# A change to a kernel

A Trainium2 kernel in Tile. Each change is traced through the code before it is run; then its result is given, and at the end why.

## The inputs

From the reference program:

~~~python
D_MODEL = 1024
BATCH = 1
SEQ = 256
DEPTH = 2
GRID_W = 64
CTX_LEN = 256
EPS = 1e-6
N_HEADS = 8
HEAD_DIM = 64
V_DIM = 2 * HEAD_DIM
QK_W = N_HEADS * 2 * HEAD_DIM
ATTN_W = N_HEADS * V_DIM
ROPE_HALF = HEAD_DIM // 2
ROPE_BASE = 10000.0
Q_BLOCK = 128
POOL_SIZES = (2, 4, 8, 16)
N_POOL_GROUPS = 4
POOL_W = D_MODEL
POOL_G = POOL_W // N_POOL_GROUPS
CONV_W = D_MODEL
CONV_K = 3
N_BRANCH = 3
N_MOD = 6
N_KEYS = 128
N_EXPERTS = N_KEYS * N_KEYS
PEER_HEADS = 8
PEER_TOPK = 16
PEER_QDIM = 256
PEER_HALF = PEER_QDIM // 2
PEER_CHUNK = 128
Q_OFF = 0
K_OFF = Q_OFF + QK_W
V_OFF = K_OFF + QK_W
POOL_OFF = V_OFF + ATTN_W
CIN_OFF = POOL_OFF + POOL_W
CB_OFF = CIN_OFF + CONV_W
CC_OFF = CB_OFF + CONV_W
GATE_OFF = CC_OFF + CONV_W
IN_W = GATE_OFF + N_BRANCH * D_MODEL
PLE_DIM = 256
MIX_WIDTH = D_MODEL
RET_HEAD_DIM = 128
RET_HEADS = (MIX_WIDTH // 2) // RET_HEAD_DIM
RET_WIDTH = RET_HEADS * RET_HEAD_DIM
MOBA_HEAD_DIM = 128
MOBA_WIDTH = MOBA_HEADS * MOBA_HEAD_DIM
def setup_inputs(seed=0):
    out = dict(first_inputs(seed))
    for name, value in second_inputs(seed + 1).items():
        if name != "x":
            out[name + "_2"] = value
    return out
def setup_inputs(seed=0):
    import zlib
    import numpy as np
    out = dict(_drawn_inputs(seed))
    spreads = {}
    factors = {'q_norm_g': 5.734,
     'k_norm_g': 5.631,
     'lam_vecs': 2.861,
     'attn_norm_g': 4.069,
     'pool_scale': 3.441,
     'norm_g_2': 2.954,
     'ret_norm_g_2': 6.261,
     'q_norm_g_2': 8.0,
     'k_norm_g_2': 8.0,
     'ple_norm_g_2': 15.82}
    for name, (base, spread) in spreads.items():
        noise = np.random.default_rng([zlib.crc32(name.encode()), seed]).standard_normal(out[name].shape)
        drawn = base * np.exp(spread * noise) if base else spread * noise
        out[name] = __import__('jax').numpy.asarray(drawn.astype(out[name].dtype))
    for name, factor in factors.items():
        out[name] = (out[name] * factor).astype(out[name].dtype)
    return out
~~~

## The kernel

This version passes the check below. Parts that the changes do not touch are left out, as marked.

~~~python
import math
from contextlib import ExitStack, contextmanager
from itertools import chain, islice
import numpy as np
import concourse.bass as bass
import concourse.tile as tile
from concourse import mybir
from concourse.masks import make_identity
F32 = mybir.dt.float32
F32R = mybir.dt.float32r
F16 = mybir.dt.float16
I32 = mybir.dt.int32
# ... lines 13 to 16 left out
PSUM = bass.MemoryType.PSUM
DRAM = bass.MemoryType.DRAM
P = 128
D = 1024
KD = 8
# ... lines 22 to 24 left out
NH = 8
# ... lines 26 to 47 left out
def _layout(a):
# ... lines 49 to 74 left out
    for l in range(DEPTH):
# ... lines 76 to 79 left out
        conv = np.stack([ch(cin), ch(cb), ch(cv)], axis=1).reshape(24, P, 1024)
        wide = np.stack([_narrow(k), _narrow(q), _narrow(v)], axis=1).reshape(12, P, 2048)
        co = np.stack([ch(g2), ch(a["conv_out_w"][l])], axis=1).reshape(16, P, 1024)
        mix = np.concatenate([np.stack([ch(g1), ch(pool)], axis=1).reshape(16, P, 1024), ch(g0)], axis=0)
        pw = np.stack([_chunks(a["pool_w"][l, g]) for g in range(4)], axis=0).reshape(8, P, 256)
        pw = pw.transpose(1, 0, 2).reshape(1, P, 2048)
        o[f"wa{l}"] = np.concatenate([
            _pairs(conv), _pairs(co), wide, pw, _pairs(mix), _pairs(ch(a["w_out"][l])),
            _pairs(ch(a["peer_wq"][l]))], axis=0)
        o[f"keys{l}"] = a["peer_keys"][l].transpose(3, 0, 1, 2).reshape(P, 16 * P)
# ... lines 90 to 97 left out
        wp = _chunks(a["w_ple_2"][l]).transpose(1, 0, 2).reshape(1, P, 2048)
        o[f"wb{l}"] = np.concatenate([
            wp, wide, _pairs(zs), _pairs(ch(a["w_out_2"][l])), _pairs(ch(a["w_ple_gate_2"][l]))], axis=0)
        o[f"p{l}"] = a["p_2"][l, 0].T.reshape(2, P, 256).transpose(1, 0, 2)
    starts = np.concatenate([[0], np.cumsum(SPANS)[:-1]])
    sel = np.stack([starts, np.diff(starts, prepend=0), np.arange(TOPK)])
# ... lines 104 to 106 left out
    ang = np.concatenate([(i // 64).astype(f)[:, None] * inv, (i % 64).astype(f)[:, None] * inv], axis=1)
    r1 = np.stack([np.cos(ang), np.sin(ang)], axis=1).astype(f)
    o["rope1"] = r1.reshape(2, P, 64).transpose(1, 0, 2)
    inv = (10000.0 ** (-np.arange(64, dtype=f) / 64)).astype(f)
    ang = i.astype(f)[:, None] * inv
    r2 = np.stack([np.cos(ang), np.sin(ang)], axis=1).astype(f)
    o["rope2"] = r2.reshape(2, P, 128).transpose(1, 0, 2)
    ic = np.zeros((4, 256), f)
    for g, wn in enumerate(POOL_SIZES):
        lo = wn // 2
        ic[g] = 1.0 / (np.clip(i + wn - lo, 0, 256) - np.clip(i - lo, 0, 256))
# ... lines 118 to 129 left out
    return {k: np.ascontiguousarray(v, dtype=f) for k, v in o.items()}
def weaver(main, n, fill, m):
    done = 0.0
    fill = iter(fill)
    for i, _ in enumerate(islice(main, n)):
        yield 0
        while done * n < (i + 1) * m:
            size = next(fill, None)
            if size is None:
                break
            done += size
            yield size
    yield from fill
def weave(main, n, fill, m):
    for _ in weaver(main, n, fill, m):
        pass
class Prog:
# ... lines 147 to 157 stand in the diff
    def wload(self, src, kind="u"):
        nc = self.nc
        raw = self.wp.tile([P, 2048], F32, tag="wraw", name="wraw", bufs=self.nraw)
        nc.sync.dma_start(raw, src)
        n = self.nunit[kind]
        out = []
        for j in range(2):
            r = raw[:, j * 1024:(j + 1) * 1024]
            hi = self.wq[kind].tile([P, 1024], F32R, tag=kind + "hi", name=kind + "hi", bufs=n)
            lo = self.wq[kind].tile([P, 1024], F32R, tag=kind + "lo", name=kind + "lo", bufs=n)
            nc.scalar.activation(hi, r, AF.Copy)
# ... lines 169 to 174 stand in the diff
    def piece(self, name, n):
        return self.ready.pop((name, n), None) or self.wload(self.g[name][n])
    def units(self, name, first, count):
        for n in range(count):
            yield from self.piece(name, first + n)
    def mm3(self, ps, terms):
        nc = self.nc
        n = len(terms)
        for i, (lh, ll, rh, rl) in enumerate(terms):
            nc.tensor.matmul(ps, lh, rh, start=(i == 0), stop=False)
            nc.tensor.matmul(ps, lh, rl, start=False, stop=False)
            nc.tensor.matmul(ps, ll, rh, start=False, stop=(i == n - 1))
    def chunk_mm(self, unit, xh, xl, t0, t1, nk=KD, koff=0):
        ps = self.pm.tile([P, 512], F32, tag="mm", name="ps_mm")
        wh, wl = unit
        o = ps[:, :t1 - t0]
        self.mm3(o, [(wh[:, k * P:(k + 1) * P], wl[:, k * P:(k + 1) * P],
                      xh[:, koff + k, t0:t1], xl[:, koff + k, t0:t1]) for k in range(nk)])
        return o
    def chunks_mm(self, units, xh, xl, t0, t1, ks=range(KD), pss=None):
        pss = pss or [self.pm.tile([P, 512], F32, tag="mm", name="ps_mm") for _ in units]
        for n, k in enumerate(ks):
            for ps, (wh, wl) in zip(pss, units):
# ... lines 198 to 201 left out
    def split(self, hi, lo, src, dve=False):
        nc = self.nc
        if dve:
            nc.vector.tensor_copy(hi, src)
        else:
            nc.scalar.activation(hi, src, AF.Copy)
        nc.vector.tensor_tensor(lo, src, hi.bitcast(F32), op=ALU.subtract)
    def sumsq(self, T):
        return {"T": T, "acc": None, "last": []}
    def sumsq_add(self, st, src, k, gather="pool"):
        nc, T = self.nc, st["T"]
        gather = {"pool": nc.gpsimd, "dve": nc.vector, None: None}[gather]
        sq = self.sp.tile([P, 512], F32, tag="t2k", name="sq")
        nc.scalar.activation(sq[:, :T], src, AF.Square)
        if gather is None:
            st["last"].append(sq)
# ... lines 218 to 225 left out
        eng.tensor_tensor(st["acc"][:, :T], st["acc"][:, :T], sq[:, :T], op=ALU.add)
    def rstd(self, st, pool=None):
        nc, T = self.nc, st["T"]
        nt = T // P
        if pool:
            src, tag, bufs = pool
            new = lambda shape, t, nm: src.tile(shape, F32, tag=tag, name=nm, bufs=bufs)
        else:
            new = lambda shape, t, nm: self.pn.tile(shape, F32, tag=t, name=nm)
        r = self.tp.tile([P, 4], F32, tag="s8", name="rst")
        n = len(st["last"])
        if n == 1:
            ps = new([P, 4], "ss0", "ps_ss")
            pss = [ps[:, tt:tt + 1] for tt in range(nt)]
        else:
            pss = [new([P, 4], f"ss{tt}", "ps_ss")[:, 0:1] for tt in range(nt)]
        for i, sq in enumerate(st["last"]):
            for tt in range(nt):
                nc.tensor.matmul(pss[tt], sq[:, tt * P:(tt + 1) * P], self.mean, start=(i == 0), stop=(i == n - 1))
        if n == 1:
            nc.vector.tensor_scalar(r[:, :nt], ps[:, :nt], EPS, None, op0=ALU.add)
        else:
            for tt in range(nt):
                nc.vector.tensor_scalar(r[:, tt:tt + 1], pss[tt], EPS, None, op0=ALU.add)
        nc.gpsimd.tensor_tensor(r[:, :nt], r[:, :nt], self.mhalf[:, :nt], op=ALU.pow)
        y = new([P, 512], "y", "ps_y")
        for tt in range(nt):
            nc.tensor.matmul(y[:, tt * P:(tt + 1) * P], r[:, tt:tt + 1].to_broadcast([P, P]), self.ident, start=True, stop=True)
        return y[:, :T]
    def norm_split(self, h, st, scale, shift, segs, pool=None, out=None, first=0):
        nc = self.nc
        y = self.rstd(st, pool)
        xh, xl = out or [self.xp.tile([P, KD, 512], F32R, tag=nm, name=nm) for nm in ("xh", "xl")]
        for k in range(KD):
            n1 = self.sp.tile([P, 512], F32, tag="t2k", name="n1")
            for s, t0, t1 in segs:
                t = slice(t0, t1)
                yt = y[:, t0 - first:t1 - first]
                if scale is None:
# ... lines 265 to 277 left out
        xh = self.xp.tile([P, KD, 512], F32R, tag="xh", name="xh")
        xl = self.xp.tile([P, KD, 512], F32R, tag="xl", name="xl")
# ... lines 280 to 289 left out
    def normps(self, bufs=1):
        with self.tc.tile_pool(name="pn", bufs=bufs, space=PSUM, reuse_waits="tile") as self.pn:
# ... lines 292 to 296 left out
    def consts(self, tmp, first):
        nc, g, cp = self.nc, self.g, self.cp
        def load(name, shape, pool=cp):
# ... lines 300 to 306 left out
        self.ident = cp.tile([P, P], F32, name="ident", tag="ident")
# ... lines 308 to 325 left out
        nc.scalar.activation(self.sc, cc, AF.Tanh, scale=0.5)
# ... lines 327 to 330 left out
        self.half = {}
        for l in range(DEPTH):
            hc = cp.tile([P, 24], F32, name=f"hconv{l}", tag=f"hconv{l}")
            nc.vector.tensor_scalar(hc, self.col["conv", l], 0.5, None, op0=ALU.mult)
            self.half["conv", l] = hc
            hp = cp.tile([P, 8], F32, name=f"hpsc{l}", tag=f"hpsc{l}")
# ... lines 337 to 340 left out
            nc.vector.tensor_scalar(ha, self.col["ang", l], 0.5 * (1.0 - lam_init), None, op0=ALU.mult)
# ... lines 342 to 351 left out
            for i in range(2):
                nc.vector.tensor_tensor(t[:, :64], lv[:, 128 * i:128 * i + 64], lv[:, 128 * i + 64:128 * i + 128], op=ALU.mult)
                nc.vector.tensor_reduce(dots[:, i:i + 1], t[:, :64], axis=AX.X, op=ALU.add)
            nc.scalar.activation(dots, dots, AF.Exp)
            lam = cp.tile([P, 1], F32, name=f"lam{l}", tag=f"lam{l}")
            nc.vector.tensor_scalar(lam, dots[:, 0:1], dots[:, 1:2], lam_init, op0=ALU.subtract, op1=ALU.add)
            self.half["lam", l] = lam
    def ropes(self, l, mp):
# ... lines 360 to 365 left out
        for i, nm in enumerate("qk"):
            gr = self.gain[nm] = rows[:, i * 64:(i + 1) * 64]
            c_ = mp.tile([P, 2, 64], F32, tag=f"rc{nm}", name=f"rc{nm}")
            s_ = mp.tile([P, 2, 64], F32, tag=f"rs{nm}", name=f"rs{nm}")
            bc = lambda ap: ap[:, None, :].to_broadcast([P, 2, 32])
# ... lines 371 to 375 left out
            self.rope[nm] = c_, s_
    def modulation(self, l, pairs, raws=None, pool=None, bufs=3):
        nc, g = self.nc, self.g
        for m2 in pairs:
            ps = self.pm.tile([P, 512], F32, tag="mm", name="ps_mod")
            for k in range(KD):
                src = g["wmod"][l, m2 * KD + k]
                if raws:
                    raw = raws.pop(0)
                elif pool:
                    raw = pool.tile([P, 2048], F32, tag="mraw", name="mraw", bufs=bufs)
                    nc.sync.dma_start(raw, src)
                else:
                    raw = self.wp.tile([P, 2048], F32, tag="wraw", name="wraw_m", bufs=self.nraw)
                    nc.sync.dma_start(raw, src)
                for c in range(4):
                    nc.tensor.matmul(ps[32 * c:32 * c + 32, :], self.sc[:, k, :], raw[:, c * 512:(c + 1) * 512],
                                     start=(k == 0), stop=(k == KD - 1), tile_position=(0, 32 * c))
                if k < KD - 1:
                    yield 0.18
            sb = self.sp.tile([P, 512], F32, tag="t2k", name="modsb")
            nc.scalar.activation(sb, ps, AF.Copy)
# ... lines 398 to 401 left out
            for m in (2 * m2, 2 * m2 + 1):
                mod = self.mod[:, l, m]
                b = self.col["bmod", l][:, m * 8:(m + 1) * 8]
                nc.vector.tensor_tensor(mod.rearrange("p (i j) s -> p i j s", i=2), pp[:, :, m % 2].rearrange("p j i s -> p i j s"),
                                        b.rearrange("p (i j) -> p i j", i=2)[:, :, :, None].to_broadcast([P, 2, 4, 2]), op=ALU.add)
                if m in (1, 4):
                    gn = self.col["n1" if m == 1 else "n2", l]
                    nc.vector.tensor_scalar(mod, mod, 1.0, None, op0=ALU.add)
                    nc.vector.tensor_tensor(mod, mod, gn[:, :, None].to_broadcast([P, KD, 2]), op=ALU.mult)
            yield 0.3
    def conv(self, l, xh, xl, yh, yl, mp, T):
        nc, g = self.nc, self.g
        ns = T // 256
        w = g[f"wa{l}"]
        tap = self.half["conv", l]
        it = self.units(f"wa{l}", 0, 12)
        for c in range(8):
            if c == 0:
                pin, pb, pc = [ps[:, :T] for ps in self.chunks_mm([next(it) for _ in range(3)], xh, xl, 0, T)]
            else:
                pin = self.chunk_mm(next(it), xh, xl, 0, T)
                yield 1
                pb = self.chunk_mm(next(it), xh, xl, 0, T)
                yield 1
                pc = self.chunk_mm(next(it), xh, xl, 0, T)
            cs = self.sp.tile([P, 512], F32, tag="t2k", name="cs")
            nc.scalar.activation(cs[:, :T], pc, AF.Copy)
            u = mp.tile([P, ns, 258], F32, tag="upad", name="upad", bufs=1)
            nc.gpsimd.memset(u[:, :ns, 0:1], 0.0)
            nc.gpsimd.memset(u[:, :ns, 257:258], 0.0)
            v3 = lambda ap: ap.rearrange("p (s t) -> p s t", s=ns)
            nc.vector.tensor_tensor(u[:, :ns, 1:257], v3(cs[:, :T]), v3(pin), op=ALU.mult)
            y = self.sp.tile([P, 512], F32, tag="t2k", name="yc")
            yv = v3(y[:, :T])
            nc.vector.tensor_scalar(yv, u[:, :ns, 0:256], tap[:, c:c + 1], None, op0=ALU.mult)
            for i in (1, 2):
                nc.vector.scalar_tensor_tensor(yv, u[:, :ns, i:i + 256], tap[:, i * 8 + c:i * 8 + c + 1], yv,
                                               op0=ALU.mult, op1=ALU.add)
# ... lines 440 to 446 stand in the diff
            pg = self.chunk_mm(next(it), xh, xl, 0, T)
            th = self.sp.tile([P, 512], F32, tag="t2k", name="th2")
# ... lines 449 to 456 stand in the diff
            pss = [self.pm.tile([P, 512], F32, tag="mm", name="ps_wide") for tt in tts]
            for k in range(KD):
                wh, wl = parts[k // 2]
                s = slice((k % 2) * 512, (k % 2 + 1) * 512)
                for tt, ps in zip(tts, pss):
                    t = slice(tt * P, (tt + 1) * P)
                    for i, (a, b) in enumerate(((xh, wh), (xh, wl), (xl, wh))):
                        self.nc.tensor.matmul(ps, a[:, k, t], b[:, s], start=(k == 0 and i == 0), stop=(k == KD - 1 and i == 2))
            yield from zip(tts, pss)
            return
        for tt in tts:
            ps = self.pm.tile([P, 512], F32, tag="mm", name="ps_wide")
            terms = []
            for k in range(KD):
                wh, wl = parts[k // 2]
                s = slice((k % 2) * 512, (k % 2 + 1) * 512)
                terms.append((xh[:, k, tt * P:(tt + 1) * P], xl[:, k, tt * P:(tt + 1) * P], wh[:, s], wl[:, s]))
            self.mm3(ps, terms)
            yield tt, ps
    def qk_head(self, l, nm, ps, t2):
        nc = self.nc
        sq = self.sp.tile([P, 512], F32, tag="t2k", name="qsq")
        nc.scalar.activation(sq, ps, AF.Square)
        ss = self.tp.tile([P, 8], F32, tag="s8", name="qss")
        nc.vector.tensor_reduce(ss, sq.rearrange("p (a b) -> p a b", b=64), axis=AX.X, op=ALU.add)
        rs = self.tp.tile([P, 8], F32, tag="s8", name="qrs")
        self.small_rstd(rs, ss, 64, 8)
        xr = self.sp.tile([P, 512], F32, tag="t2k", name="qxr")
        v3 = lambda ap: ap.rearrange("p (a b) -> p a b", b=64)
        v4 = lambda ap: ap.rearrange("p (t a b) -> p t a b", t=2, b=64)
        nc.vector.tensor_tensor(v3(xr), v3(ps), rs[:, :, None].to_broadcast([P, 8, 64]), op=ALU.mult)
        if t2 >= 1:
            gr = self.gain[nm]
            nc.gpsimd.tensor_tensor(v3(xr), v3(xr), gr[:, None, :].to_broadcast([P, 8, 64]), op=ALU.mult)
            return xr
        o = self.sp.tile([P, 512], F32, tag="t2k", name="qo")
        tm = self.sp.tile([P, 512], F32, tag="t2k", name="qtm")
        c_, s_ = self.rope[nm]
        nc.gpsimd.tensor_tensor(v4(o), v4(xr), c_[:, :, None, :].to_broadcast([P, 2, 4, 64]), op=ALU.mult)
        for a in range(2):
            nc.vector.tensor_tensor(v4(tm)[:, :, :, 32 * a:32 * a + 32], v4(xr)[:, :, :, 32 - 32 * a:64 - 32 * a],
                                    s_[:, :, None, 32 * a:32 * a + 32].to_broadcast([P, 2, 4, 32]), op=ALU.mult)
        nc.vector.tensor_tensor(o, o, tm, op=ALU.add)
        return o
    def narrow_mm(self, piece, xh, xl, t2):
        ps = self.pm.tile([P, 512], F32, tag="mm", name="ps_nar")
        for j in range(2):
            t = slice((2 * t2 + j) * P, (2 * t2 + j + 1) * P)
            terms = []
            for k in range(KD):
                wh, wl = piece[k // 4]
                s = slice((k % 4) * 256, (k % 4 + 1) * 256)
                terms.append((xh[:, k, t], xl[:, k, t], wh[:, s], wl[:, s]))
            self.mm3(ps[:, j * 256:(j + 1) * 256], terms)
        return ps
# ... lines 512 to 548 stand in the diff
        lam = self.half["lam", l]
# ... lines 550 to 566 stand in the diff
            mx = self.tp.tile([P, 2], F32, tag="s2", name="mx")
# ... lines 568 to 574 stand in the diff
                ei = self.sp.tile([P, 512], F32, tag="t2k", name="ei")
                nc.scalar.activation(ei[:, :nk], ss[i][:, :nk], AF.Exp, bias=mx[:, i:i + 1], scale=scale, accum_out=sm[:, i:i + 1])
                e.append(ei)
            nc.vector.reciprocal(sm, sm)
            nc.vector.tensor_tensor(sm[:, 1:2], sm[:, 1:2], lam, op=ALU.mult)
# ... lines 580 to 585 stand in the diff
            pt = self.pt.tile([P, 4, P], F32, tag="tr", name="ps_at")
            for j in range(n4):
                nc.tensor.transpose(pt[:, j, :], e[:, j * P:(j + 1) * P], self.ident)
            aTs[n] = self.sp.tile([P, 4, P], F32, tag="t2k", name="aT")
            nc.scalar.activation(aTs[n][:, :n4, :], pt[:, :n4, :], AF.Copy)
        def values(n):
            h, tt = items[n]
            V, k0 = qkvs[h // 2][2], es.pop(n)[1]
            n4 = (512 - k0) // P
            aT = aTs.pop(n)
            pv = self.pt.tile([P, P], F32, tag="tr", name="ps_pv")
            for j in range(n4):
                nc.tensor.matmul(pv, aT[:, j, :], V[:, k0 // P + j, (h % 2) * P:(h % 2 + 1) * P], start=(j == 0), stop=(j == n4 - 1))
            junk = self.tp.tile([P, P], F32, tag="s128", name="junk", bufs=4)
            s1 = self.tp.tile([P, 1], F32, tag="s2", name="os")
            nc.scalar.activation(junk, pv, AF.Square, accum_out=s1)
# ... lines 602 to 608 stand in the diff
            if n < N:
                scores(n)
            yield
            if 1 <= n <= N:
                values(n - 1)
            if n >= 2:
                h, tt = items[n - 2]
# ... lines 616 to 626 stand in the diff
        ns = T // 256
        qts = list(range(T // P))
# ... lines 629 to 635 stand in the diff
            self.mp = E(tc.tile_pool(name=f"att{l}", bufs=1, reuse_waits="tile"))
# ... lines 637 to 647 stand in the diff
                conv = self.conv(l, xh, xl, yh, yl, mp, T)
                next(conv)
                if late:
                    late()
                self.ropes(l, self.mp)
# ... lines 653 to 683 stand in the diff
                nc.sync.dma_start(invcnt, g["invcnt"][:, gi, :])
                pwr = self.sp.tile([P, 512], F32, tag="t2k", name="pwr")
                nc.sync.dma_start(pwr, w[32][:, gi * 512:(gi + 1) * 512])
                pwh = mp.tile([P, 512], F32R, tag="pwh", name="pwh")
                pwl = mp.tile([P, 512], F32R, tag="pwl", name="pwl")
                self.split(pwh, pwl, pwr)
            th1 = mp.tile([P, T], F32, tag="th", name="th1", bufs=2)
            nc.scalar.activation(th1, pg, AF.Tanh, scale=0.5)
            yield 1
            pu = self.chunk_mm(next(it), xh, xl, 0, T)
# ... lines 694 to 700 left out
            nc.scalar.activation(u[:, :, 8:264], v3(pu), AF.Copy)
            cur, n, step = u, 272, 1
            for r in range(gi + 1):
                n -= step
                nx = mp.tile([P, ns, 272], F32, tag=f"pw{r % 2}", name=f"pw{r % 2}", bufs=1)
                nc.vector.tensor_tensor(nx[:, :, :n], cur[:, :, :n], cur[:, :, step:step + n], op=ALU.add)
                cur, step = nx, step * 2
            o0 = 8 - POOL_SIZES[gi] // 2
            pool = self.sp.tile([P, 512], F32, tag="t2k", name="pooled")
            nc.gpsimd.tensor_tensor(v3(pool[:, :T]), cur[:, :, o0:o0 + 256],
                                    invcnt[:, None, :].to_broadcast([P, ns, 256]), op=ALU.mult)
            nc.vector.tensor_tensor(v3(pool[:, :T]), v3(pool[:, :T]), u[:, :, 8:264], op=ALU.subtract)
            self.split(ph[:, h % 2, :T], pl[:, h % 2, :T], pool[:, :T])
# ... lines 714 to 731 stand in the diff
            c = 2 * gi + j
# ... lines 733 to 741 stand in the diff
        sts = [self.sumsq(256) for _ in segs]
        def add(c, ps, n, t0, t1):
            self.residual(l, 2, c, hT, ps, t0, t1)
            for i, (a, b) in enumerate(segs):
                if t0 <= a and b <= t1:
                    self.sumsq_add(sts[i], hT[:, c, a:b], c)
        with ExitStack() as cx:
            mp = cx.enter_context(self.tc.tile_pool(name=f"mp4{l}", bufs=1, reuse_waits="tile"))
            self.pn = cx.enter_context(self.tc.tile_pool(name=f"pn{l}", bufs=1, space=PSUM, reuse_waits="tile"))
            mh = mp.tile([P, KD, T], F32R, tag="mh", name="mh")
            ml = mp.tile([P, KD, T], F32R, tag="ml", name="ml")
            for k in range(KD):
                self.split(mh[:, k, :T], ml[:, k, :T], merged[:, k, :T])
            it = self.units(f"wa{l}", 45, 4)
            first = self.chunks_mm([next(it) for _ in range(3)], mh, ml, 0, T)
            whole = KD if T == 256 else 6
            for c in range(whole):
                add(c, first.pop(0) if first else self.chunk_mm(next(it), mh, ml, 0, T), 0, 0, T)
            ends = [next(it) for _ in range(whole, KD)]
            xn = None
            for i, (t0, t1) in enumerate(segs):
                for c, unit in zip(range(whole, KD), ends):
                    add(c, self.chunk_mm(unit, mh, ml, t0, t1), i, t0, t1)
                if i == 0:
                    self.preload(f"wa{l}", range(49, 51))
                xn = self.norm_split(hT, sts[i], lambda k, s: self.mod[:, l, 4, k, s:s + 1],
                                     lambda k, s: self.mod[:, l, 3, k, s:s + 1], [(i, t0, t1)], out=xn, first=t0)
        self.dump(f"h{l}m", hT)
        return xn
    def residual(self, l, m, c, hT, ps, t0, t1):
        for s in range(t0 // 256, t1 // 256):
            t = slice(s * 256, (s + 1) * 256)
            self.nc.vector.scalar_tensor_tensor(hT[:, c, t], ps[:, s * 256 - t0:(s + 1) * 256 - t0], self.mod[:, l, m, c, s:s + 1],
                                                hT[:, c, t], op0=ALU.mult, op1=ALU.add)
    def peer(self, l, hT, T, xh, xl):
# ... lines 777 to 782 left out
        with ExitStack() as cx:
            E = cx.enter_context
            self.hsp = E(tc.tile_pool(name=f"hs{l}", bufs=2, reuse_waits="tile"))
            with ExitStack() as c:
                gp = c.enter_context(tc.tile_pool(name=f"picks{l}", bufs=1, reuse_waits="tile"))
                self.pa = c.enter_context(tc.tile_pool(name=f"psc{l}", bufs=2, space=PSUM, reuse_waits="tile"))
                self.pt = c.enter_context(tc.tile_pool(name=f"pg{l}", bufs=3, space=PSUM, reuse_waits="tile"))
                picks = [gp.tile([P, T], F16, tag=f"pk{i}", name=f"pk{i}") for i in range(4)]
                lead = self.lead(l, xh, xl, T, hd)
                pay = {"q": 0.0, "r": PAY[l][0], "g": PAY[l][1]}
                due = done = 0
                for kind in chain(self.select(l, xh, xl, T, gp, picks), self.expand(l, T, picks, gd)):
                    due += pay[kind]
                    while done < due and next(lead, lead) is not lead:
                        done += 1
                for _ in lead:
                    pass
                if f"route{l}" in self.dbg:
                    for i in range(4):
                        t = self.sp.tile([P, T], F32, tag="t2k", name="dbgt")
                        nc.vector.tensor_copy(t, picks[i])
                        nc.sync.dma_start(self.dbg[f"route{l}"][:, i, :T], t)
            with ExitStack() as c:
                self.pp = c.enter_context(tc.tile_pool(name=f"peerv{l}", bufs=1, reuse_waits="tile"))
                self.wq["v"] = c.enter_context(tc.tile_pool(name=f"wv{l}", bufs=1, reuse_waits="tile"))
# ... lines 808 to 811 left out
                while lead or rest:
                    for src in (rest, lead):
                        if src:
                            jobs += src.pop(0)
                keep = None
                if T == 256:
                    zero = self.sp.tile([P, 512], F32R, tag="t2k", name="zero")
                    nc.vector.tensor_scalar(zero, self.ident[:, None, :].to_broadcast([P, 4, P]), 0.0, None, op0=ALU.mult)
# ... lines 820 to 823 left out
                mods = self.modulation(1, range(3)) if l == 0 else iter(())
                for n in range(64):
                    if n % 2 == 0 and n > 1:
                        next(mods, None)
# ... lines 828 to 861 left out
    def values(self, l, job, hT, T, keep, last=False, part=None, st=None):
# ... lines 863 to 887 left out
    def select(self, l, xh, xl, T, gp, picks):
        nc, g = self.nc, self.g
        nt = T // P
        with self.tc.tile_pool(name=f"select{l}", bufs=1, reuse_waits="tile") as kp:
            keys = kp.tile([P, 16, P], F32, tag="keys", name="keys")
# ... lines 893 to 897 left out
                t = self.sp.tile([P, 256], F32, tag="t2k", name="selr")
# ... lines 899 to 902 left out
            it = self.units(f"wa{l}", 49, 8)
# ... lines 904 to 907 left out
                sc = self.sp.tile([P, 4, P], F32, tag="t2k", name="sc_sb")
# ... lines 909 to 920 left out
                qt = self.sp.tile([P, 512], F32, tag="t2k", name="qt")
# ... lines 922 to 929 left out
    def route(self, l, tt, S, I, picks, kp):
# ... lines 931 to 947 left out
        ps = kp.tile([P, 8, 16], U32, tag="psn", name="psn")
# ... lines 949 to 979 left out
        pt = self.pt.tile([P, 3, P], F32, tag="tr", name="ps_rt")
        for i, src in enumerate((d[1], d[2], te)):
# ... lines 982 to 992 left out
    def expand(self, l, T, picks, gd):
        nc = self.nc
        i1, i2, gh, gl = picks
        with self.tc.tile_pool(name=f"expand{l}", bufs=1, reuse_waits="tile") as kp:
# ... lines 997 to 1000 left out
            for n in range(T // 8 + 1):
# ... lines 1002 to 1012 left out
                if now:
# ... lines 1014 to 1017 left out
                    for t4 in range(2):
                        pg = self.pt.tile([P, 4, P], F32, tag="tr", name="ps_g")
# ... lines 1020 to 1051 left out
    def second(self, l, hT, st):
        nc, g, tc = self.nc, self.g, self.tc
        T = 256
# ... lines 1055 to 1059 left out
        with ExitStack() as c:
            mp = c.enter_context(tc.tile_pool(name=f"sb{l}", bufs=1, reuse_waits="tile"))
            self.pa = c.enter_context(tc.tile_pool(name=f"pa_s{l}", bufs=2, space=PSUM, reuse_waits="tile"))
            self.pt = c.enter_context(tc.tile_pool(name=f"pt_s{l}", bufs=2, space=PSUM, reuse_waits="tile"))
            self.po = c.enter_context(tc.tile_pool(name=f"po_s{l}", bufs=1, space=PSUM, reuse_waits="tile"))
# ... lines 1065 to 1073 left out
            mask = self.sp.tile([P, 2, 256], F32, tag="t2k", name="mask")
# ... lines 1075 to 1086 left out
            fill = chain(islice(zm, 1), islice(proj, 2), islice(zm, 1), islice(proj, 2), islice(zm, 1), islice(proj, 2), zm)
            weave(self.attention2(b, mh, ml), 20, fill, 16)
            fill = chain(self.zgate(l, range(4, 8), xh, xl, b), self.ple(l, eT, mp))
# ... lines 1090 to 1092 left out
            it = self.units(f"wb{l}", 17, 4)
# ... lines 1094 to 1102 left out
            it = self.units(f"wb{l}", 21, 4)
            first = [ps[:, :T] for ps in self.chunks_mm([next(it) for _ in range(3)], xh, xl, 0, T)]
            for k in range(KD):
                ps = first.pop(0) if first else self.chunk_mm(next(it), xh, xl, 0, T)
                th = self.sp.tile([P, 512], F32, tag="t2k", name="thg")
# ... lines 1108 to 1118 left out
        T = 256
        pt_ = self.sp.tile([P, 2, T], F32, tag="t2k", name="pT")
# ... lines 1121 to 1135 left out
    def zgate(self, l, heads, xh, xl, b):
        it = self.units(f"wb{l}", 13 + heads[0] // 2, 2)
# ... lines 1138 to 1142 left out
    def qkv2(self, l, br, xh, xl, mp, b):
# ... lines 1144 to 1146 left out
        late = []
        def turn(o, dst, tt):
            pt = self.pt.tile([P, 4, P], F32, tag="tr", name="ps_t2")
            for j in range(4):
                nc.tensor.transpose(pt[:, j, :], o[:, j * P:(j + 1) * P], self.ident)
            nc.scalar.activation(dst[:, :, tt * P:(tt + 1) * P], pt, AF.Copy)
        for qi, nm in enumerate("qkv"):
# ... lines 1154 to 1159 left out
            for tt, ps in self.wide_mm(f"wb{l}", first, xh, xl, range(2), outer=(first == 1)):
# ... lines 1161 to 1166 left out
                o = self.sp.tile([P, 512], F32, tag="t2k", name="o2")
                if br == "m":
                    ss = self.tp.tile([P, 4], F32, tag="s8", name="ss2")
                    junk = self.sp.tile([P, 512], F32, tag="t2k", name="junk2")
# ... lines 1171 to 1176 left out
                else:
                    tm = self.sp.tile([P, 512], F32, tag="t2k", name="tm2")
# ... lines 1179 to 1182 left out
                    t1, t2 = v3(tm)[:, :, 0:64], v3(tm)[:, :, 64:128]
# ... lines 1184 to 1191 left out
    def attention2(self, b, mh, ml):
        nc = self.nc
        scale = 128 ** -0.5
        items = [(h, tt) for h in range(4) for tt in range(2)]
        es, aTs, ons, po = {}, {}, {}, None
        def scores(n):
            h, tt = items[n]
            nk = (tt + 1) * P
            ps = self.pa.tile([P, 512], F32, tag="at", name="ps_s2")
            nc.tensor.matmul(ps[:, :nk], b["qm"][:, h, tt * P:(tt + 1) * P], b["km"][:, h, :nk], start=True, stop=True)
            s = self.sp.tile([P, 512], F32, tag="t2k", name="s2")
# ... lines 1203 to 1208 left out
        def turn(n):
            tt = items[n][1]
            pt = self.pt.tile([P, 4, P], F32, tag="tr", name="ps_at2")
            for j in range(tt + 1):
                nc.tensor.transpose(pt[:, j, :], es[n][0][:, j * P:(j + 1) * P], self.ident)
            aTs[n] = self.sp.tile([P, 4, P], F32, tag="t2k", name="aT2")
            nc.scalar.activation(aTs[n][:, :tt + 1, :], pt[:, :tt + 1, :], AF.Copy)
# ... lines 1216 to 1218 left out
            pv = self.pt.tile([P, P], F32, tag="tr", name="ps_pv2")
# ... lines 1220 to 1223 left out
        for n in range(10):
# ... lines 1225 to 1231 left out
            if n >= 2:
                h, tt = items[n - 2]
                if tt == 0:
                    po = self.po.tile([P, 512], F32, tag="ot", name="ps_o2")
# ... lines 1236 to 1238 left out
                    m = self.sp.tile([P, 512], F32, tag="t2k", name="mm2")
# ... lines 1240 to 1242 left out
    def retention2(self, l, b, mh, ml):
        nc = self.nc
        sTs, ons = {}, {}
        for n in range(6):
# ... lines 1247 to 1249 left out
                sT = self.sp.tile([P, 512], F32, tag="t2k", name="sT")
# ... lines 1251 to 1256 left out
            if 0 <= h < 4:
                assert 4 + h in b["done"]
                po = self.po.tile([P, 512], F32, tag="ot", name="ps_o3")
                for tt in range(2):
                    nc.tensor.transpose(po[:, tt * P:(tt + 1) * P], ons.pop((h, tt)), self.ident)
                m = self.sp.tile([P, 512], F32, tag="t2k", name="mr2")
# ... lines 1263 to 1272 left out
                    pv = self.pt.tile([P, P], F32, tag="tr", name="ps_pv3")
# ... lines 1274 to 1288 left out
        nc.scalar.activation(out, pz, AF.Tanh, scale=0.5)
        nc.vector.scalar_tensor_tensor(out, out, 1.0, pz, op0=ALU.add, op1=ALU.mult)
    def run(self, stages=99):
        nc, tc, g = self.nc, self.tc, self.g
        with ExitStack() as ctx:
            E = ctx.enter_context
            self.cp = E(tc.tile_pool(name="consts", bufs=1))
            self.wp = E(tc.tile_pool(name="weights", bufs=2))
            self.xp = E(tc.tile_pool(name="xn", bufs=1))
            self.sp = E(tc.tile_pool(name="work", bufs=8))
            self.tp = E(tc.tile_pool(name="tiny", bufs=6))
# ... lines 1300 to 1306 left out
            with tc.tile_pool(name="setup", bufs=1, side="right", reuse_waits="tile") as tmp, self.normps():
# ... lines 1308 to 1325 left out
            for l in range(DEPTH):
# ... lines 1327 to 1329 left out
                late = None
                if l:
                    xh, xl = st[0]
                    late = lambda: self.norm_split(hT, st[1], self.scale(l), self.shift(l), [(1, 256, 512)],
                                                   pool=(self.pa, "at", 2), out=(xh, xl), first=256)
                with tc.tile_pool(name=f"mix{l}", bufs=1, reuse_waits="tile") as self.mp:
                    merged = self.mixer(l, xh, xl, T, late)
                    if l == 0:
                        hp = E(tc.tile_pool(name="resid", bufs=1, side="right", reuse_waits="tile"))
# ... lines 1339 to 1364 left out
~~~

## The check

Each version is built for the chip and then run in the instruction-level simulator with its race detector on. The run must end, and the outputs must be finite and agree with the reference within bounds. A version can fail by a data race, a semaphore race, a deadlock, NaN or inf, wrong values, a read of memory that it has not written, or a refusal by the build. The simulator fills memory that was never written with NaN and refuses most reads of bytes that still belong to an earlier tile. Tile gives a tile its slot at its first write; tiles of one tag take their slots in the order in which the code first writes them, while other ready work may be reordered; a deadlock over slots is found when the kernel is built. The race detector takes semaphore waits and drains, with what follows from them, as order. Queue order serves between TensorE's matmuls and transposes, except in the row-tile case below; on another engine it does not order a compute instruction's write after an earlier compute instruction's read, whatever the distance. It also counts as data races, when nothing orders them, two engines on one PSUM bank and 32-partition quadrant, reads included; two matmuls from different row tiles of one tiling mode into one bank and quadrant; and two Pool instructions in which different Q7 cores both read or both write the same 16 partitions, the cores being counted from each operand's start partition. A wait on an engine's compute instruction covers its earlier compute instructions. Most reads of SBUF or PSUM bytes last written under another tensor's name are refused, padding included.

## Change 1, to the kernel above

~~~diff
--- before.py
+++ after.py
@@ -147,11 +147,6 @@
     def __init__(self, nc, tc, g, dbg=None):
         self.nc, self.tc, self.g = nc, tc, g
         self.dbg = dbg or {}
-    def dumpqkv(self, l, h, Q, KT, V):
-        nt = Q.shape[1]
-        self.dump(f"Q{l}_{h}", Q)
-        self.dump(f"K{l}_{h}", KT)
-        self.dump(f"V{l}_{h}", V)
     def dump(self, name, ap):
         if name in self.dbg:
             self.nc.sync.dma_start(self.dbg[name], ap)
@@ -169,6 +164,14 @@
             nc.vector.tensor_tensor(lo, r, hi.bitcast(F32), op=ALU.subtract)
             out.append((hi, lo))
         return out
+    def wload1(self, src):
+        nc = self.nc
+        raw = self.wp.tile([P, 2048], F32, tag="wraw", name="wraw", bufs=self.nraw)
+        nc.sync.dma_start(raw[:, :1024], src)
+        hi = self.wp.tile([P, 1024], F32R, tag="uhi", name="uhi", bufs=self.nunit["u"])
+        lo = self.wp.tile([P, 1024], F32R, tag="ulo", name="ulo", bufs=self.nunit["u"])
+        self.split(hi, lo, raw[:, :1024])
+        return hi, lo
     def preload(self, name, pieces):
         for n in pieces:
             self.ready[name, n] = self.wload(self.g[name][n])
@@ -440,7 +443,7 @@
             nc.vector.tensor_tensor(y[:, :T], y[:, :T], pb, op=ALU.mult)
             self.split(yh[:, c, :T], yl[:, c, :T], y[:, :T])
             yield 1
-    def conv_out(self, l, xh, xl, yh, yl, merged, T):
+    def conv_out(self, l, xh, xl, yh, yl, T):
         nc = self.nc
         it = self.units(f"wa{l}", 12, 8)
         for c in range(8):
@@ -449,8 +452,18 @@
             nc.scalar.activation(th[:, :T], pg, AF.Tanh, scale=0.5)
             yield 1
             po = self.chunk_mm(next(it), yh, yl, 0, T)
-            nc.vector.scalar_tensor_tensor(merged[:, c, :T], th[:, :T], 1.0, po, op0=ALU.add, op1=ALU.mult)
+            nc.vector.tensor_scalar(th[:, :T], th[:, :T], 1.0, None, op0=ALU.add)
+            self.add_merged(c, po, th[:, :T])
             yield 1
+    def add_merged(self, c, a, b):
+        nc = self.nc
+        if c not in self.begun:
+            self.begun.add(c)
+            nc.vector.tensor_tensor(self.merged[:, c], a, b, op=ALU.mult)
+            return
+        t = self.sp.tile([P, 512], F32, tag="t2k", name="mt")[:, :a.shape[-1]]
+        nc.vector.tensor_tensor(t, a, b, op=ALU.mult)
+        nc.gpsimd.tensor_tensor(self.merged[:, c], self.merged[:, c], t, op=ALU.add)
     def wide_mm(self, w, first, xh, xl, tts, outer=False):
         parts = self.piece(w, first) + self.piece(w, first + 1)
         if outer:
@@ -512,37 +525,56 @@
     def qkv(self, l, hp, xh, xl, T, out):
         nc = self.nc
         w = self.g[f"wa{l}"]
-        KT = self.mp.tile([P, 2, 512], F32, tag="KT", name="KT", bufs=2)
-        Q = self.mp.tile([P, T // P, 256], F32, tag="Q", name="Q", bufs=2)
+        Q = self.mp.tile([P, 2, 2, T], F32R, tag="Q", name="Q", bufs=2)
         V = self.mp.tile([P, 4, 256], F32, tag="V", name="V", bufs=2)
-        out[hp] = (Q, KT, V)
-        pk = self.wload(w[20 + 3 * hp])
+        out[hp] = (Q, [], V)
         late = []
-        def keys(t2, o):
+        def turn(o):
             pt = self.pt.tile([P, 4, P], F32, tag="tr", name="ps_kt")
             for j in range(4):
                 nc.tensor.transpose(pt[:, j, :], o[:, j * P:(j + 1) * P], self.ident)
-            nc.scalar.activation(KT[:, :, t2 * 256:(t2 + 1) * 256].rearrange("p h (t k) -> p t h k", t=2),
-                                 pt.rearrange("p (t h) k -> p t h k", t=2), AF.Copy)
-        for t2 in range(2):
-            late.append((t2, self.qk_head(l, "k", self.narrow_mm(pk, xh, xl, t2), t2)))
-            yield 512 // T
-        pk = self.wload(w[21 + 3 * hp])
-        for t2 in range(T // 256):
-            o = self.qk_head(l, "q", self.narrow_mm(pk, xh, xl, t2), t2)
-            if late:
-                keys(*late.pop(0))
-            nc.scalar.activation(Q[:, 2 * t2:2 * t2 + 2, :].rearrange("p a b -> p (a b)"), o, AF.Copy)
-            yield 512 // T
-        pk = self.wload(w[22 + 3 * hp])
-        for t2 in range(2):
-            ps = self.narrow_mm(pk, xh, xl, t2)
-            if late:
-                keys(*late.pop(0))
-            nc.scalar.activation(V[:, 2 * t2:2 * t2 + 2, :].rearrange("p a b -> p (a b)"), ps, AF.Copy)
-            yield 512 // T
-        self.dumpqkv(l, 2 * hp, Q, KT, V)
-    def attention(self, l, qkvs, qts, aoT):
+            return pt.rearrange("p (t h) k -> p h t k", t=2)
+        def keys(t2, i, o):
+            pt = turn(o)
+            for h in range(2):
+                if len(out[hp][1]) == h:
+                    nk = 3 if T == 512 else 4
+                    assert 2 * hp + h - nk < 0 or 2 * hp + h - nk in self.scored, (l, hp, h)
+                    out[hp][1].append(self.mp.tile([P, 2, 2, 512], F32R, tag="K", name="K", bufs=nk))
+                hi, lo = (out[hp][1][h][:, i, n, t2 * 256:(t2 + 1) * 256].rearrange("p (t k) -> p t k", t=2) for n in range(2))
+                self.split(hi, lo, pt[:, h])
+        def queries(t2, i, o):
+            q = Q[:, :, i, t2 * 256:(t2 + 1) * 256].rearrange("p h (t k) -> p h t k", t=2)
+            nc.scalar.activation(q, turn(o), AF.Copy)
+        def stack(nm, o, i):
+            d = self.sp.tile([P, 512], F32, tag="t2k", name="twice")
+            d4 = d.rearrange("p (a n b) -> p a n b", n=2, b=64)
+            src = o.rearrange("p (a i b) -> p a i b", i=2, b=64)[:, :, i]
+            if nm == "k":
+                nc.scalar.activation(d4, src[:, :, None, :].to_broadcast([P, 4, 2, 64]), AF.Copy)
+            else:
+                nc.scalar.activation(d4[:, :, 0].bitcast(F32R), src, AF.Copy)
+                nc.vector.tensor_tensor(d4[:, :, 1], src, d4[:, :, 0], op=ALU.subtract)
+            return d
+        def flush(n):
+            for _ in range(min(n, len(late))):
+                f, *a = late.pop(0)
+                f(*a)
+        step = 512 // T
+        order = "kqv" if hp == 0 else "vqk"
+        for nm in order:
+            pk = self.wload(w[20 + 3 * hp + "kqv".index(nm)])
+            for t2 in range(T // 256 if nm == "q" else 2):
+                ps = self.narrow_mm(pk, xh, xl, t2)
+                flush(2)
+                if nm == "v":
+                    nc.scalar.activation(V[:, 2 * t2:2 * t2 + 2, :].rearrange("p a b -> p (a b)"), ps, AF.Copy)
+                else:
+                    o = self.qk_head(l, nm, ps, t2)
+                    late += [(queries if nm == "q" else keys, t2, i, stack(nm, o, i)) for i in range(2)]
+                yield step
+        flush(4)
+    def attention(self, l, qkvs, qts, xh, xl, T):
         nc = self.nc
         nt = len(qts)
         scale = 64 ** -0.5
@@ -550,17 +582,9 @@
         items = [(h, tt) for h in range(NH) for tt in qts]
         N = len(items)
         es, aTs, ons, po = {}, {}, {}, None
-        def prepare(h):
-            Q = qkvs[h // 2][0]
-            pq = self.pt.tile([P, 4, P], F32, tag="tr", name="ps_qt")
-            for tt in qts:
-                nc.tensor.transpose(pq[:, tt, :], Q[:, tt, (h % 2) * P:(h % 2 + 1) * P], self.ident)
-            qp = self.qpad[h % 2]
-            nc.scalar.activation(qp[0:64, 0, :nt * P], pq[0:64, :nt, :].rearrange("p a b -> p (a b)"), AF.Copy)
-            nc.scalar.activation(qp[64:128, 1, :nt * P], pq[64:128, :nt, :].rearrange("p a b -> p (a b)"), AF.Copy)
         def scores(n):
             h, tt = items[n]
-            KT, qp = qkvs[h // 2][1], self.qpad[h % 2]
+            Q, K = qkvs[h // 2][0], qkvs[h // 2][1][h % 2]
             k0 = 0 if tt < 2 else 256
             nk = 512 - k0
             ss = [self.pa.tile([P, 512], F32, tag="at", name=f"ps_s{i}") for i in range(2)]
@@ -568,7 +592,8 @@
             sm = self.tp.tile([P, 2], F32, tag="s2", name="sm")
             e = []
             for i in range(2):
-                nc.tensor.matmul(ss[i][:, :nk], qp[:, i, tt * P:(tt + 1) * P], KT[:, h % 2, k0:512], start=True, stop=True)
+                for n2 in range(2):
+                    nc.tensor.matmul(ss[i][:, :nk], Q[:, h % 2, i, tt * P:(tt + 1) * P], K[:, i, n2, k0:512], start=(n2 == 0), stop=(n2 == 1))
                 nc.vector.tensor_reduce(mx[:, i:i + 1], ss[i][:, :nk], axis=AX.X, op=ALU.max, negate=True)
             nc.vector.tensor_scalar(mx, mx, scale, None, op0=ALU.mult)
             for i in range(2):
@@ -580,6 +605,8 @@
             nc.vector.tensor_scalar(e[1][:, :nk], e[1][:, :nk], sm[:, 1:2], None, op0=ALU.mult)
             nc.vector.scalar_tensor_tensor(e[0][:, :nk], e[0][:, :nk], sm[:, 0:1], e[1][:, :nk], op0=ALU.mult, op1=ALU.subtract)
             es[n] = e[0], k0
+            if tt == nt - 1:
+                self.scored.add(h)
         def turn(n):
             e, k0 = es[n]
             n4 = (512 - k0) // P
@@ -602,7 +629,12 @@
             self.small_rstd(s1, s1, 128, 1)
             ons[n] = self.tp.tile([P, P], F32, tag="s128", name="on", bufs=4)
             nc.vector.tensor_scalar(ons[n], pv, s1, None, op0=ALU.mult)
-        prepare(0)
+        def gate(h):
+            pg = self.chunk_mm(self.wload1(self.g[f"wa{l}"][41 + h // 2, :, (h % 2) * 1024:(h % 2 + 1) * 1024]), xh, xl, 0, T)
+            th = self.mp.tile([P, T], F32, tag="th0", name="th0")
+            nc.scalar.activation(th, pg, AF.Tanh, scale=0.5)
+            nc.vector.tensor_scalar(th, th, 1.0, self.half["ang", l], op0=ALU.add, op1=ALU.mult)
+            return th
         for n in range(N + 2):
             if 1 <= n <= N:
                 turn(n - 1)
@@ -616,11 +648,11 @@
                 if tt == 0:
                     po = self.po.tile([P, 512], F32, tag="ot", name="ps_ot")
                 nc.tensor.transpose(po[:, tt * P:(tt + 1) * P], ons.pop(n - 2), self.ident)
+                if tt == 0:
+                    th = gate(h)
                 if tt == nt - 1:
-                    nc.scalar.activation(aoT[:, h, :], po[:, :nt * P], AF.Copy, scale=self.half["ang", l])
+                    self.add_merged(h, po[:, :nt * P], th)
                     self.done.add(h)
-            if n + 1 < N and items[n + 1][1] == 0:
-                prepare(items[n + 1][0])
             yield
     def mixer(self, l, xh, xl, T, late):
         nc, g, tc = self.nc, self.g, self.tc
@@ -629,7 +661,7 @@
         w = g[f"wa{l}"]
         v3 = lambda ap: ap.rearrange("p (s t) -> p s t", s=ns)
         merged = self.mp.tile([P, KD, T], F32, tag="merged", name="merged")
-        aoT = self.mp.tile([P, NH, T], F32, tag="aoT", name="aoT")
+        self.merged, self.begun = merged, set()
         with ExitStack() as cx:
             E = cx.enter_context
             outer = self.mp
@@ -637,11 +669,7 @@
             self.pa = E(tc.tile_pool(name=f"pa{l}", bufs=2, space=PSUM, reuse_waits="tile"))
             self.pt = E(tc.tile_pool(name=f"pt{l}", bufs=2, space=PSUM, reuse_waits="tile"))
             self.po = E(tc.tile_pool(name=f"po{l}", bufs=1, space=PSUM, reuse_waits="tile"))
-            self.qpad = [self.mp.tile([P, 2, T], F32, tag=f"qpad{i}", name=f"qpad{i}") for i in range(2)]
-            for i in range(2):
-                nc.gpsimd.memset(self.qpad[i][64:128, 0, :], 0.0)
-                nc.gpsimd.memset(self.qpad[i][0:64, 1, :], 0.0)
-            qkvs, self.done = {}, set()
+            qkvs, self.done, self.scored = {}, set(), set()
             with tc.tile_pool(name=f"conv{l}", bufs=1, reuse_waits="tile") as mp:
                 yh = mp.tile([P, KD, T], F32R, tag="yh", name="yh")
                 yl = mp.tile([P, KD, T], F32R, tag="yl", name="yl")
@@ -653,31 +681,31 @@
                 for _ in self.qkv(l, 0, xh, xl, T, qkvs):
                     pass
                 fill = chain(islice(conv, 6), self.qkv(l, 1, xh, xl, T, qkvs), islice(conv, 12),
-                             self.qkv(l, 2, xh, xl, T, qkvs), conv, self.conv_out(l, xh, xl, yh, yl, merged, T))
-                att = self.attention(l, qkvs, qts, aoT)
+                             self.qkv(l, 2, xh, xl, T, qkvs), conv, self.conv_out(l, xh, xl, yh, yl, T))
+                att = self.attention(l, qkvs, qts, xh, xl, T)
                 qs = 6 if l == 0 else 10
                 weave(att, 40 if l == 0 else 18, fill, 21 + 16 + 2 * qs)
             self.dump(f"conv{l}", merged)
             with tc.tile_pool(name=f"pool{l}", bufs=1, reuse_waits="tile") as mp:
-                mix = self.gate_pool(l, xh, xl, aoT, merged, mp, T)
+                mix = self.gate_pool(l, xh, xl, mp, T)
                 mods = self.modulation(0, [1, 2], pool=mp, bufs=1) if l == 0 else iter(())
-                fill = chain(self.qkv(l, 3, xh, xl, T, qkvs), weaver(mods, 16, mix, 24))
+                fill = chain(self.qkv(l, 3, xh, xl, T, qkvs), weaver(mods, 16, mix, 17))
                 weave(att, 28 if l == 0 else 18, fill, 20 + qs)
             self.mp = outer
         self.dump(f"merged{l}", merged)
         return merged
-    def gate_pool(self, l, xh, xl, aoT, merged, mp, T):
+    def gate_pool(self, l, xh, xl, mp, T):
         nc, g = self.nc, self.g
         ns = T // 256
         w = g[f"wa{l}"]
         v3 = lambda ap: ap.rearrange("p (s t) -> p s t", s=ns)
-        it = self.units(f"wa{l}", 33, 12)
+        it = self.units(f"wa{l}", 33, 8)
         late = None
         for h in range(NH):
             gi = h // 2
             pg = self.chunk_mm(next(it), xh, xl, 0, T)
             if late:
-                self.pool_out(l, late, merged, mp, T)
+                self.pool_out(l, late, T)
                 late = None
             if h % 2 == 0:
                 invcnt = mp.tile([P, 256], F32, tag="invcnt", name="invcnt")
@@ -714,18 +742,9 @@
             yield 1
             if h % 2 == 1:
                 late = (gi, ph, pl, thp, th1, pwh, pwl)
-        for h in range(NH):
-            pg = self.chunk_mm(next(it), xh, xl, 0, T)
-            if late:
-                self.pool_out(l, late, merged, mp, T)
-                late = None
-            assert h in self.done
-            th0 = self.sp.tile([P, 512], F32, tag="t2k", name="th0")
-            nc.scalar.activation(th0[:, :T], pg, AF.Tanh, scale=0.5)
-            nc.vector.scalar_tensor_tensor(th0[:, :T], th0[:, :T], 1.0, aoT[:, h, :], op0=ALU.add, op1=ALU.mult)
-            nc.gpsimd.tensor_tensor(merged[:, h, :T], merged[:, h, :T], th0[:, :T], op=ALU.add)
-            yield 1
-    def pool_out(self, l, late, merged, mp, T):
+        yield 0.5
+        self.pool_out(l, late, T)
+    def pool_out(self, l, late, T):
         nc = self.nc
         gi, ph, pl, th0, th1, pwh, pwl = late
         for j, th in enumerate((th0, th1)):
@@ -733,9 +752,7 @@
             s = slice(j * 256, (j + 1) * 256)
             py = self.chunk_mm((pwh[:, s], pwl[:, s]), ph, pl, 0, T, nk=2)
             nc.vector.tensor_scalar(th, th, 1.0, self.half["psc", l][:, c:c + 1], op0=ALU.add, op1=ALU.mult)
-            tm = self.sp.tile([P, 512], F32, tag="t2k", name="ptm")
-            nc.vector.tensor_tensor(tm[:, :T], th, py, op=ALU.mult)
-            nc.gpsimd.tensor_tensor(merged[:, c, :T], merged[:, c, :T], tm[:, :T], op=ALU.add)
+            self.add_merged(c, py, th)
     def mixer_out(self, l, merged, hT, T):
         nc, w = self.nc, self.g[f"wa{l}"]
         segs = [(s * 256, (s + 1) * 256) for s in range(T // 256)]
~~~

### Trace

1. The hunks in order.
- `dumpqkv` goes.
- `wload1` is new: half of a `wraw` tile, one `uhi` and one `ulo` tile.
- `conv_out` ends in `add_merged`, which multiplies into `self.merged[:, c]` first and afterwards adds through a `t2k` tile on Pool.
- `qkv`: `Q` becomes [P,2,2,T] F32R, `K` is one [P,2,2,512] F32R tile per head (3 or 4 buffers). The order is "kqv" for hp 0 and "vqk" otherwise. Transposes are queued in `late` and emitted by `flush`.
- `attention`: `prepare` and `qpad` go; two matmuls per `ss[i]`; `self.scored`; `gate(h)` with an `mm` tile and the `th0` tag; `aoT` goes.
- `mixer` weaves with a pool fill of 17; `gate_pool` loses its last loop and ends in `yield 0.5` and `pool_out`; `pool_out` uses `add_merged`.

2. `wload1`: which columns? The concatenation gives conv 0–11, co 12–19, wide 20–31, pw 32, mix 33–44, so g0 fills 41–44. Head h reads piece `41 + h // 2`, half `h % 2`, as `wload` numbers its units. Only `raw[:, :1024]` is read, and the DMA writes exactly that. Whether `self.wq["u"]` is `self.wp` stands in lines left out.

3. Unit slots. After c = 2 of `conv`, nine units are used, so one of a pair stays held. `pk` holds two and `gate` one: four. The first conv chunk, `[next(it) for _ in range(3)]`, already needs two pieces, hence four units. The count fits what passed.

4. `mm` banks. `conv` can hold `pin` and `pb` over a yield, and `gate` then takes a third. The first `chunks_mm` already needs three. In the pool phase modulation holds one, `pg` one, `py` one, with no `gate` inside that stretch. No cycle.

5. `add_merged` operands: `a` is PSUM (`po`, `py`), `b` is SBUF, so VectorE has one PSUM input; the PSUM page allows at most one. The Pool add sees SBUF only. `begun` is filled in code order, so each column's first access is a write.

6. Score arithmetic. `stack` lays q as (hi, lo) in 64+64 columns, k twice. After the transpose, `Q` partitions 0–63 hold hi and 64–127 lo. K's n = 0 is hi and n = 1 lo, so the two matmuls sum all four products. The `start`/`stop` flags form one group per bank. `pt` index (t h) matches the `a` index of `src`. Closed.

7. Layer 0, first weave: n = 40, m = 49. For hp = 1 the first `keys` runs in the 12th fill item (done 11): 11·40 = 440 < (i+1)·49 gives i+1 = 9. Nine main yields have passed; `scores(3)` precedes the 7th. The assert for 3 − 3 = 0 holds. For hp = 2, item 30 (done 29): 1160 < (i+1)·49 gives i+1 = 24; head 2's last `scores(11)` precedes the 23rd yield. Holds.

8. Layer 0, second weave: n = 28, m = 26. Head 6 is first scored at n = 24, the 49th main yield overall, i = 8 here. After i = 7 the bound is 8·26 = 208; done 6 gives 168 < 208, so a 7th item is pulled, which runs `flush(4)` on the way. K for heads 6 and 7 is whole.

9. Layer 1, sizes: 18 + 18 main yields = 2(N + 2) gives N = 16, nt = 2, T = 256, `step` = 2, `qs` = 10. `qkv` has five items: v0, v1, q0, k0, k1.

10. V in layer 1, first weave (n = 18, m = 57). For hp = 2, v0 is pulled at done = 6 + 10 + 12 = 28: 504 < 9·57 = 513, so i = 8, after nine main yields. `values(3)`, the last reader of hp 0's V, comes before the 10th. The write of the third V (two buffers) is therefore traced before that read. Is it a cycle? The stalled write holds only an `mm` bank; `values(3)` needs a `tr` slot and `aT`, not that bank or the new V. It can go ahead, and the slot then frees.

11. Layer 1, hp 2 keys: heads 0 and 1 must be scored; first `keys` in k1 at done = 36: 648/57 needs i+1 = 12, and `scores(3)` precedes yield 7. Head 4 is needed at yield 17; by then done exceeds 50, beyond 38. Fine.

12. Layer 1, second weave: n = 18, m = 20 + 10 = 30, fill beginning with `qkv(l, 3)`. The rule is `while done * n < (i + 1) * m`. i=0: 0 < 30, done 2 (36). i=1: 36 < 60, done 4 (72). i=2: 72 < 90, done 6 (108). i=3: 108 < 120, done 8 (144). i=4: 144 < 150, done 10 (180). i=5: 180 < 180 is false, so nothing is pulled. `qkv(3)` is suspended at the `yield step` of k1.

13. What is written by then? The order is "vqk". At k0, `flush(2)` emits the two queries. At k1, `flush(2)` emits `keys(0, 0)` and `keys(0, 1)`, which write columns 0:256 of K for heads 6 and 7. `late += ...` then queues `keys` for t2 = 1; only `flush(4)` after the loop emits those, and that needs a sixth pull.

14. What does main do next? The first weave used 18 yields, ending with n = 8. i = 0 and 1 are n = 9, i = 2 and 3 are n = 10, i = 4 and 5 are n = 11, so i = 6 begins n = 12: `scores(12)`, items[12] = (6, 0). With tt < 2, `k0 = 0` and the matmul reads `K[:, i, n2, 0:512]`. Columns 256:512 have no writer yet in program order. Tile orders reads after earlier-traced writes; a write traced later cannot feed this read. Head 6's K is the seventh of a four-buffer tag, so it takes a reused slot whose upper half still holds an earlier head's keys. The `assert` on `scored` guards slot reuse, not completeness.

15. Remaining places: Q for hp 3 is written at k0, before `scores(12)`. `th0` has one buffer, and each use ends in `add_merged` before the next head's `gate`. The last `pool_out` follows `yield 0.5` and has its tiles.

16. Weighing: the V order in step 10 can resolve. The read in step 14 is fixed by integer arithmetic on every schedule: head 6 of layer 1 reads half a K tile before its write. The forecast is a refused read of bytes not written under this tile.

Verdict before the run: it reads memory that it has not written, or goes out of bounds (chance of passing: 4 in 100).

### Result

The version read memory that it had not written, or went out of bounds.

~~~text
RuntimeError: Attempt to read data for sbuf tensor K_23509 (id: 2716) accessed memory that's potentially conflicting with
  - K_21179 (line 543, 
~~~

## Trying a fix

Steps 12 to 14 found this fault. `K_23509` is likely head 6's tile in layer 1, whose columns 256:512 `scores(12)` reads before `flush(4)` writes them, and `K_21179` the earlier tile in its slot. The message is cut after `line 543`, which it gives to the earlier tile.

~~~diff
--- before.py
+++ after.py
@@ -573,6 +573,7 @@
                     o = self.qk_head(l, nm, ps, t2)
                     late += [(queries if nm == "q" else keys, t2, i, stack(nm, o, i)) for i in range(2)]
+                if nm == order[-1] and t2 == 1:
+                    flush(4)
                 yield step
-        flush(4)
     def attention(self, l, qkvs, qts, xh, xl, T):
         nc = self.nc
~~~

The fifth item of layer 1's `qkv` now ends with both halves of K written, and it is drawn at i = 4, before `scores(12)`. Layer 0 and every other head pair no longer need an extra pull either. The tiles and the fill counts stay the same; the last two `twice` tiles are released sooner. The remaining risk is a later fault that this read hid, such as in the pool phase or slot order after the two adjacent transposes. Chance of passing: 80 in 100.

The patched version passed the check.

The pass confirms that both K halves are written before layer 1's head 6 reads them. The patch cures the fault by tracing those writes before the fifth yield; on a chip the patched version was not run. It gives up the deferral of the last two `keys` calls behind the next woven item. Another place is the second weave's count: `21 + qs` makes layer 1's test at i = 5 read 180 < 186 (not run).

## Why change 1 failed

The deciding rule is the checker's: most reads of bytes that still belong to an earlier tile are refused, this matmul's among them. The code supplies the order, since Tile orders a read only after writes traced before it.

Before the change, `keys(*late.pop(0))` ran ahead of a `yield` in the q and v items, so the fifth item in layer 1 left nothing unwritten behind it.

A chip would be harmed: the code gives that read no earlier writer for the upper half, so stale keys would enter the scores (not run).

The trace in hindsight. The forecast of the failing version was right, and steps 12 to 14 decided it.

Step 8 is false in its timing: "After i = 7 the bound is 8·26 = 208; done 6 gives 168 < 208, so a 7th item is pulled". That pull already comes at i = 6, where 168 < 7 · 26 = 182; its conclusion that K is whole in time stands.

Step 3 leaned on left-out lines for `self.wq["u"]`, as step 2 says. Both versions got through the build, which settles the doubts on unit slots (step 3) and on the V write traced before `values(3)` (step 10), which the patched version keeps: 504 < 513 at i = 8.

To carry over. When a generator defers its last writes past its final yield and a ratio weaves it with the reader, count the pull that resumes it after that yield, for each layer's sizes and with the strict comparison. An assert on slot reuse does not show that the new tile is complete.
